# First-layer modulation prologue: dividing one quarter of the ada weight product differently between the Vector engine and the TensorEngine

A Trainium2 kernel in raw Bass, reviewed for correctness before it was run.

## The reference

~~~python
import jax, jax.numpy as jnp
from jax import lax
import numpy as np
D_MODEL = 1024
BATCH = 1
SEQ = 256
DEPTH = 2
CHUNK = 64
LEFT_CHUNKS = 8
BAND = (LEFT_CHUNKS + 1) * CHUNK
HEAD_DIM = 64
N_HEADS_A = 8
N_HEADS_C = 8
WIDTH_A = N_HEADS_A * HEAD_DIM
WIDTH_C = N_HEADS_C * HEAD_DIM
POOL_WINDOWS = (2, 4, 8, 16)
N_POOL_GROUPS = 4
POOL_GROUP_DIM = 128
WIDTH_B = N_POOL_GROUPS * POOL_GROUP_DIM
REL_CLIP = 128
N_REL = 2 * REL_CLIP + 1
N_BRANCHES = 3
D_FF = 2816
Q_BLOCK = 128
N_MOD = 9
EPS = 1e-6
NEG_INF = -1e30
SPLIT_SIZES = (WIDTH_A, WIDTH_A, WIDTH_A, WIDTH_B, WIDTH_C, WIDTH_C, WIDTH_C, N_HEADS_C, N_BRANCHES * D_MODEL)
D_IN = sum(SPLIT_SIZES)
SPLIT_POINTS = tuple(int(p) for p in np.cumsum(SPLIT_SIZES)[:-1])
def rms_norm(x, gain):
    xf = x.astype(jnp.float32)
    y = xf * lax.rsqrt(jnp.mean(xf * xf, axis=-1, keepdims=True) + EPS)
    return (y * gain.astype(jnp.float32)).astype(x.dtype)
def modulate(h, shift, scale):
    return h * (1 + scale[:, None, :]) + shift[:, None, :]
def swiglu(h, w_gate, w_up, w_down):
    return (jax.nn.silu(h @ w_gate) * (h @ w_up)) @ w_down
def chunked_relpos_attention(q, k, v, gq, gk, rel_bias):
    B, S, H, dh = q.shape
    nc = S // CHUNK
    qf = rms_norm(q, gq).astype(jnp.float32) * (dh ** -0.5)
    kf = rms_norm(k, gk).astype(jnp.float32)
    qc = qf.reshape(B, nc, CHUNK, H, dh)
    pad = ((0, 0), (LEFT_CHUNKS * CHUNK, 0), (0, 0), (0, 0))
    kp = jnp.pad(kf, pad).reshape(B, nc + LEFT_CHUNKS, CHUNK, H, dh)
    vp = jnp.pad(v, pad).reshape(B, nc + LEFT_CHUNKS, CHUNK, H, dh)
    band_idx = np.arange(nc)[:, None] + np.arange(LEFT_CHUNKS + 1)[None, :]
    kb = kp[:, band_idx].reshape(B, nc, BAND, H, dh)
    vb = vp[:, band_idx].reshape(B, nc, BAND, H, dh)
    logits = jnp.einsum('bnqhd,bnkhd->bhnqk', qc, kb)
    rel = np.arange(CHUNK)[:, None] + LEFT_CHUNKS * CHUNK - np.arange(BAND)[None, :]
    rel_idx = np.clip(rel, -REL_CLIP, REL_CLIP) + REL_CLIP
    bias = rel_bias[:, rel_idx].astype(jnp.float32)
    valid = np.repeat(band_idx >= LEFT_CHUNKS, CHUNK, axis=1)
    logits = jnp.where(valid[None, None, :, None, :], logits + bias[None, :, None], NEG_INF)
    p = jax.nn.softmax(logits, axis=-1).astype(v.dtype)
    out = jnp.einsum('bhnqk,bnkhd->bnqhd', p, vb)
    return out.reshape(B, S, H * dh)
def multiscale_pool(u, w_pool, pool_scale):
    B, S, _ = u.shape
    uf = u.astype(jnp.float32)
    cs = jnp.concatenate([jnp.zeros((B, 1, WIDTH_B), jnp.float32), jnp.cumsum(uf, axis=1)], axis=1)
    t = jnp.arange(S, dtype=jnp.float32)
    diffs = []
    for g, w in enumerate(POOL_WINDOWS):
        sl = slice(g * POOL_GROUP_DIM, (g + 1) * POOL_GROUP_DIM)
        csg = cs[:, :, sl]
        upper = csg[:, 1:]
        lower = jnp.pad(csg[:, :S + 1 - w], ((0, 0), (w - 1, 0), (0, 0)))
        count = jnp.minimum(t + 1, float(w))[None, :, None]
        diffs.append((upper - lower) / count - uf[:, :, sl])
    d = jnp.stack(diffs, axis=2).astype(u.dtype)
    y = jnp.einsum('bsgc,gce->bsge', d, w_pool).reshape(B, S, WIDTH_B)
    return y * pool_scale
def forgetting_attention(q, k, v, gq, gk, f_logit):
    B, S, H, dh = q.shape
    qf = rms_norm(q, gq).astype(jnp.float32) * (dh ** -0.5)
    kf = rms_norm(k, gk).astype(jnp.float32)
    cum_logf = jnp.cumsum(jax.nn.log_sigmoid(f_logit.astype(jnp.float32)), axis=1)
    cum_k = cum_logf.transpose(0, 2, 1)
    kpos = jnp.arange(S)
    def block(i):
        start = i * Q_BLOCK
        qb = lax.dynamic_slice_in_dim(qf, start, Q_BLOCK, axis=1)
        cq = lax.dynamic_slice_in_dim(cum_k, start, Q_BLOCK, axis=2)
        logits = jnp.einsum('bqhd,bkhd->bhqk', qb, kf) + (cq[..., None] - cum_k[:, :, None, :])
        qpos = start + jnp.arange(Q_BLOCK)
        mask = kpos[None, :] <= qpos[:, None]
        logits = jnp.where(mask[None, None], logits, NEG_INF)
        p = jax.nn.softmax(logits, axis=-1).astype(v.dtype)
        return jnp.einsum('bhqk,bkhd->bqhd', p, v)
    out = lax.map(block, jnp.arange(S // Q_BLOCK))
    return out.transpose(1, 0, 2, 3, 4).reshape(B, S, H * dh)
def hybrid_mixer(h, w_in, qk_gain, rel_bias, forget_bias, w_pool, pool_scale, w_branch, w_out):
    B, S, _ = h.shape
    proj = h @ w_in
    qa, ka, va, ub, qc, kc, vc, f_lin, g_lin = jnp.split(proj, SPLIT_POINTS, axis=-1)
    ha = lambda t: t.reshape(B, S, N_HEADS_A, HEAD_DIM)
    hc = lambda t: t.reshape(B, S, N_HEADS_C, HEAD_DIM)
    ya = chunked_relpos_attention(ha(qa), ha(ka), ha(va), qk_gain[0], qk_gain[1], rel_bias)
    yb = multiscale_pool(ub, w_pool, pool_scale)
    yc = forgetting_attention(hc(qc), hc(kc), hc(vc), qk_gain[2], qk_gain[3], f_lin + forget_bias)
    ys = jnp.stack([ya, yb, yc], axis=2)
    branch = jnp.einsum('bsnw,nwd->bsnd', ys, w_branch)
    gates = jax.nn.sigmoid(g_lin.reshape(B, S, N_BRANCHES, D_MODEL))
    merged = jnp.sum(gates * branch, axis=2)
    return merged @ w_out
def first_inputs(seed: int = 0) -> dict:
    key = jax.random.key(seed)
    ks = jax.random.split(key, 18)
    nrm = lambda k, shape, s: jax.random.normal(k, shape, jnp.float32) * s
    return {
        "x": nrm(ks[0], (BATCH, SEQ, D_MODEL), 1.0),
        "c": nrm(ks[1], (BATCH, D_MODEL), 1.0),
        "w_ada": nrm(ks[2], (DEPTH, D_MODEL, N_MOD * D_MODEL), 0.5 * D_MODEL ** -0.5),
        "b_ada": nrm(ks[3], (DEPTH, N_MOD * D_MODEL), 0.02),
        "norm_gain": 1.0 + nrm(ks[4], (DEPTH, 3, D_MODEL), 0.05),
        "ffn_w_gate": nrm(ks[5], (DEPTH, 2, D_MODEL, D_FF), D_MODEL ** -0.5),
        "ffn_w_up": nrm(ks[6], (DEPTH, 2, D_MODEL, D_FF), D_MODEL ** -0.5),
        "ffn_w_down": nrm(ks[7], (DEPTH, 2, D_FF, D_MODEL), D_FF ** -0.5),
        "w_in": nrm(ks[8], (DEPTH, D_MODEL, D_IN), D_MODEL ** -0.5),
        "qk_gain": 1.0 + nrm(ks[9], (DEPTH, 4, HEAD_DIM), 0.05),
        "rel_bias": nrm(ks[10], (DEPTH, N_HEADS_A, N_REL), 0.5),
        "forget_bias": 1.0 + 3.0 * jax.random.uniform(ks[11], (DEPTH, N_HEADS_C), jnp.float32),
        "w_pool": nrm(ks[12], (DEPTH, N_POOL_GROUPS, POOL_GROUP_DIM, POOL_GROUP_DIM), POOL_GROUP_DIM ** -0.5),
        "pool_scale": 1.0 + nrm(ks[13], (DEPTH, WIDTH_B), 0.05),
        "w_branch": nrm(ks[14], (DEPTH, N_BRANCHES, WIDTH_A, D_MODEL), WIDTH_A ** -0.5),
        "w_out": nrm(ks[15], (DEPTH, D_MODEL, D_MODEL), D_MODEL ** -0.5),
    }
def first_block(x, c, w_ada, b_ada, norm_gain, ffn_w_gate, ffn_w_up, ffn_w_down, w_in, qk_gain,
              rel_bias, forget_bias, w_pool, pool_scale, w_branch, w_out):
    B = x.shape[0]
    c_act = jax.nn.silu(c)
    for l in range(DEPTH):
        mod = (c_act @ w_ada[l] + b_ada[l]).reshape(B, N_MOD, D_MODEL)
        h = modulate(rms_norm(x, norm_gain[l, 0]), mod[:, 0], mod[:, 1])
        x = x + 0.5 * mod[:, 2][:, None, :] * swiglu(h, ffn_w_gate[l, 0], ffn_w_up[l, 0], ffn_w_down[l, 0])
        h = modulate(rms_norm(x, norm_gain[l, 1]), mod[:, 3], mod[:, 4])
        x = x + mod[:, 5][:, None, :] * hybrid_mixer(h, w_in[l], qk_gain[l], rel_bias[l], forget_bias[l],
                                                      w_pool[l], pool_scale[l], w_branch[l], w_out[l])
        h = modulate(rms_norm(x, norm_gain[l, 2]), mod[:, 6], mod[:, 7])
        x = x + 0.5 * mod[:, 8][:, None, :] * swiglu(h, ffn_w_gate[l, 1], ffn_w_up[l, 1], ffn_w_down[l, 1])
    return x
HEADS_PER_GROUP = 8
DILATION_GROUPS = ((128, 1), (512, 4), (2048, 16))
N_GROUPS = len(DILATION_GROUPS)
N_ATTN_HEADS = N_GROUPS * HEADS_PER_GROUP
QKV_WIDTH = N_ATTN_HEADS * HEAD_DIM
ATTN_OUT = HEADS_PER_GROUP * HEAD_DIM
CONV_WIDTH = D_MODEL
CONV_K = 3
D_FF_2 = ((8 * D_MODEL // 3) + 127) // 128 * 128
IN_WIDTH = 3 * QKV_WIDTH + 3 * CONV_WIDTH + 2 * D_MODEL
NUM_BUCKETS = 32
MAX_DISTANCE = 2048
BLOCK = 128
N_SUB = 3
NEG_INF_2 = -1e30
def _t5_bucket(dist):
    exact = NUM_BUCKETS // 2
    d = np.maximum(dist, 1).astype(np.float32)
    large = exact + (np.log(d / exact) / np.log(MAX_DISTANCE / exact) * (NUM_BUCKETS - exact)).astype(np.int32)
    large = np.minimum(large, NUM_BUCKETS - 1)
    return np.where(dist < exact, dist, large).astype(np.int32)
def _rmsnorm(x, g):
    xf = x.astype(jnp.float32)
    y = xf * lax.rsqrt(jnp.mean(xf * xf, axis=-1, keepdims=True) + EPS) * g.astype(jnp.float32)
    return y.astype(x.dtype)
def _swiglu(h, w_gate, w_up, w_down):
    return (jax.nn.silu(h @ w_gate) * (h @ w_up)) @ w_down
def _causal_dwconv(u, w):
    rhs = w.astype(u.dtype).reshape(CONV_K, 1, u.shape[-1])
    return lax.conv_general_dilated(u, rhs, window_strides=(1,), padding=[(CONV_K - 1, 0)],
                                    dimension_numbers=("NWC", "WIO", "NWC"),
                                    feature_group_count=u.shape[-1])
def _dilated_window_attention(q, k, v, bias_tab, window, dilation):
    B, S, H, E = q.shape
    span = window // dilation
    L = S // dilation
    nb = -(-L // BLOCK)
    Lp = nb * BLOCK
    def to_sub(t):
        t = t.reshape(B, L, dilation, H, E)
        return jnp.pad(t, ((0, 0), (0, Lp - L), (0, 0), (0, 0), (0, 0)))
    qs, ks, vs = to_sub(q), to_sub(k), to_sub(v)
    qb = qs.reshape(B, nb, BLOCK, dilation, H, E)
    def key_blocks(t):
        tp = jnp.pad(t, ((0, 0), (BLOCK, 0), (0, 0), (0, 0), (0, 0)))
        prev = tp[:, :Lp].reshape(B, nb, BLOCK, dilation, H, E)
        cur = t.reshape(B, nb, BLOCK, dilation, H, E)
        return jnp.concatenate([prev, cur], axis=2)
    kb, vb = key_blocks(ks), key_blocks(vs)
    i = np.arange(BLOCK)[:, None]
    j = np.arange(2 * BLOCK)[None, :]
    rel = i - j + BLOCK
    band = (rel >= 0) & (rel <= span)
    first_ok = (np.arange(nb)[:, None, None] > 0) | (j[None] >= BLOCK)
    mask = jnp.asarray(band[None] & first_ok)[None, :, None, None]
    bucket = jnp.asarray(_t5_bucket(np.maximum(rel, 0) * dilation))
    bias = jnp.transpose(bias_tab[bucket].astype(jnp.float32), (2, 0, 1))
    logits = jnp.einsum("bnqrhe,bnkrhe->bnrhqk", qb, kb).astype(jnp.float32) * (HEAD_DIM ** -0.5)
    logits = jnp.where(mask, logits + bias, NEG_INF_2)
    m = jnp.max(logits, axis=-1, keepdims=True)
    p = jnp.exp(logits - m)
    s = jnp.sum(p, axis=-1)
    o = jnp.einsum("bnrhqk,bnkrhe->bnqrhe", p, vb.astype(jnp.float32))
    s_q = jnp.transpose(s, (0, 1, 4, 2, 3))
    o = o / s_q[..., None]
    lse = jnp.transpose(m[..., 0] + jnp.log(s), (0, 1, 4, 2, 3))
    o = o.reshape(B, Lp, dilation, H, E)[:, :L].reshape(B, S, H, E)
    lse = lse.reshape(B, Lp, dilation, H)[:, :L].reshape(B, S, H)
    return o, lse
def _mixer(h, w_in, conv_w, w_conv_out, w_attn_out, w_o, rel_bias):
    B, S, _ = h.shape
    u = h @ w_in
    splits = np.cumsum([QKV_WIDTH, QKV_WIDTH, QKV_WIDTH, CONV_WIDTH, CONV_WIDTH, CONV_WIDTH, D_MODEL])
    q, k, v, cb, cc, ch, g_conv, g_attn = jnp.split(u, splits, axis=-1)
    y_conv = (cb * _causal_dwconv(cc * ch, conv_w)) @ w_conv_out
    q = q.reshape(B, S, N_GROUPS, HEADS_PER_GROUP, HEAD_DIM)
    k = k.reshape(B, S, N_GROUPS, HEADS_PER_GROUP, HEAD_DIM)
    v = v.reshape(B, S, N_GROUPS, HEADS_PER_GROUP, HEAD_DIM)
    outs, lses = [], []
    for g, (window, dilation) in enumerate(DILATION_GROUPS):
        tab = rel_bias[:, g * HEADS_PER_GROUP:(g + 1) * HEADS_PER_GROUP]
        o_g, lse_g = _dilated_window_attention(q[:, :, g], k[:, :, g], v[:, :, g], tab, window, dilation)
        outs.append(o_g)
        lses.append(lse_g)
    alpha = jax.nn.softmax(jnp.stack(lses, axis=0), axis=0)
    o = jnp.sum(alpha[..., None] * jnp.stack(outs, axis=0), axis=0)
    y_attn = o.reshape(B, S, ATTN_OUT).astype(h.dtype) @ w_attn_out
    merged = jax.nn.sigmoid(g_conv) * y_conv + jax.nn.sigmoid(g_attn) * y_attn
    return merged @ w_o
def second_inputs(seed: int = 0) -> dict:
    key = jax.random.key(seed)
    ks = jax.random.split(key, 16)
    f32 = jnp.float32
    def nrm(k, shape, fan_in):
        return jax.random.normal(k, shape, f32) * (fan_in ** -0.5)
    return {
        "x": jax.random.normal(ks[0], (BATCH, SEQ, D_MODEL), f32),
        "c": jax.random.normal(ks[1], (BATCH, D_MODEL), f32),
        "ada_w": nrm(ks[2], (DEPTH, D_MODEL, N_SUB * 3 * D_MODEL), D_MODEL),
        "ada_b": 0.02 * jax.random.normal(ks[3], (DEPTH, N_SUB * 3 * D_MODEL), f32),
        "norm_g": 1.0 + 0.05 * jax.random.normal(ks[4], (DEPTH, N_SUB, D_MODEL), f32),
        "ffn_w_gate": nrm(ks[5], (DEPTH, 2, D_MODEL, D_FF_2), D_MODEL),
        "ffn_w_up": nrm(ks[6], (DEPTH, 2, D_MODEL, D_FF_2), D_MODEL),
        "ffn_w_down": nrm(ks[7], (DEPTH, 2, D_FF_2, D_MODEL), D_FF_2),
        "w_in": nrm(ks[8], (DEPTH, D_MODEL, IN_WIDTH), D_MODEL),
        "conv_w": nrm(ks[9], (DEPTH, CONV_K, CONV_WIDTH), CONV_K),
        "w_conv_out": nrm(ks[10], (DEPTH, CONV_WIDTH, D_MODEL), CONV_WIDTH),
        "w_attn_out": nrm(ks[11], (DEPTH, ATTN_OUT, D_MODEL), ATTN_OUT),
        "w_o": nrm(ks[12], (DEPTH, D_MODEL, D_MODEL), D_MODEL),
        "rel_bias": 0.5 * jax.random.normal(ks[13], (NUM_BUCKETS, N_ATTN_HEADS), f32),
        "final_g": 1.0 + 0.05 * jax.random.normal(ks[14], (D_MODEL,), f32),
    }
def second_block(x, c, ada_w, ada_b, norm_g, ffn_w_gate, ffn_w_up, ffn_w_down, w_in, conv_w,
              w_conv_out, w_attn_out, w_o, rel_bias, final_g):
    cs = jax.nn.silu(c)
    B = c.shape[0]
    for l in range(DEPTH):
        mod = (cs @ ada_w[l] + ada_b[l]).reshape(B, N_SUB, 3, D_MODEL)[:, :, :, None, :]
        h = _rmsnorm(x, norm_g[l, 0]) * (1.0 + mod[:, 0, 1]) + mod[:, 0, 0]
        x = x + 0.5 * mod[:, 0, 2] * _swiglu(h, ffn_w_gate[l, 0], ffn_w_up[l, 0], ffn_w_down[l, 0])
        h = _rmsnorm(x, norm_g[l, 1]) * (1.0 + mod[:, 1, 1]) + mod[:, 1, 0]
        x = x + mod[:, 1, 2] * _mixer(h, w_in[l], conv_w[l], w_conv_out[l], w_attn_out[l], w_o[l], rel_bias)
        h = _rmsnorm(x, norm_g[l, 2]) * (1.0 + mod[:, 2, 1]) + mod[:, 2, 0]
        x = x + 0.5 * mod[:, 2, 2] * _swiglu(h, ffn_w_gate[l, 1], ffn_w_up[l, 1], ffn_w_down[l, 1])
    return _rmsnorm(x, final_g)
def setup_inputs(seed=0):
    out = dict(first_inputs(seed))
    for name, value in second_inputs(seed + 1).items():
        if name != "x":
            out[name + "_2"] = value
    return out
def reference(
    x, c, w_ada, b_ada, norm_gain, ffn_w_gate, ffn_w_up, ffn_w_down, w_in, qk_gain, rel_bias,
    forget_bias, w_pool, pool_scale, w_branch, w_out, c_2, ada_w_2, ada_b_2, norm_g_2,
    ffn_w_gate_2, ffn_w_up_2, ffn_w_down_2, w_in_2, conv_w_2, w_conv_out_2, w_attn_out_2, w_o_2,
    rel_bias_2, final_g_2,
):
    x = first_block(
        x, c, w_ada, b_ada, norm_gain, ffn_w_gate, ffn_w_up, ffn_w_down, w_in, qk_gain,
        rel_bias, forget_bias, w_pool, pool_scale, w_branch, w_out,
    )
    return second_block(
        x, c_2, ada_w_2, ada_b_2, norm_g_2, ffn_w_gate_2, ffn_w_up_2, ffn_w_down_2, w_in_2,
        conv_w_2, w_conv_out_2, w_attn_out_2, w_o_2, rel_bias_2, final_g_2,
    )
_drawn_inputs = setup_inputs
def setup_inputs(seed=0):
    import zlib
    import numpy as np
    out = dict(_drawn_inputs(seed))
    spreads = {}
    factors = {'qk_gain': 7.405, 'pool_scale': 3.37}
    for name, (base, spread) in spreads.items():
        noise = np.random.default_rng([zlib.crc32(name.encode()), seed]).standard_normal(out[name].shape)
        drawn = base * np.exp(spread * noise) if base else spread * noise
        out[name] = __import__('jax').numpy.asarray(drawn.astype(out[name].dtype))
    for name, factor in factors.items():
        out[name] = (out[name] * factor).astype(out[name].dtype)
    return out
~~~

## The kernel before

This version passed the check below.

Parts that the change does not touch are left out, as marked.

~~~python
from contextlib import ExitStack
import numpy as np
import concourse.bass as bass
from concourse import mybir
F32 = mybir.dt.float32
F32R = mybir.dt.float32r
ALU = mybir.AluOpType
ACT = mybir.ActivationFunctionType
AX_X = mybir.AxisListType.X
P = 128
D = 1024
S = 256
TT = S // P
DEPTH = 2
D_FF = 2816
HEAD = 64
GROUPS2 = 3
REL = 257
TAB = 384
EPS = 1e-6
NEG = -1e30
POOL_W = (2, 4, 8, 16)
SLOTS = 4
RAW = 4
STAGES = [("f", ("a", "b")[layer // 2], "f")[sub] for layer in range(4) for sub in range(3)]
UNITS = {"f": 33, "a": 36, "b": 48}
BLOCKS = (512, 256, 512, 512, 512, 512)
LAST = len(BLOCKS) - 1
SIDE = 1
PARTS = tuple(c // 256 for c in BLOCKS)
# ... lines 31 to 41 left out
GATE, UP, DOWN = ffn_units()
FIRST_COL = tuple(sum(BLOCKS[:i]) for i in range(len(BLOCKS)))
A_Q, A_K, A_V, B_U, C_Q, C_K, C_V, F_LIN, G_LIN = 0, 512, 1024, 1536, 2048, 2560, 3072, 3584, 3592
COLS_A = [("u", B_U), ("gb", G_LIN + D), ("gb", G_LIN + D + 512), ("q", A_Q), ("k", A_K), ("wb", None),
          ("q", C_Q), ("k", C_K), ("v", A_V), ("v", C_V),
          ("g", G_LIN), ("g", G_LIN + 512), ("g", G_LIN + 2 * D), ("g", G_LIN + 2 * D + 512)]
G_A, WA, WC, WO_A = 20, 28, 30, 32
WB = 10
TAKEN_A = [(0, 0), (1, 0), (0, 1), (1, 1), (2, 0), (2, 1), (8, 0), (8, 1), (9, 0), (9, 1),
           (10, 0), (10, 1), (11, 0), (11, 1), (12, 0), (12, 1), (13, 0), (13, 1)]
SUM_HEAD = 3
BANK_A = {0: 0, 1: 2, 2: 0, 3: 2, 4: 0, 6: 2, 7: 0, 8: 2, 9: 0, 10: 0, 11: 0, 12: 0, 13: 0}
PART_A = [0, 1, 2, 3, 4, 6, 7, 8, 9, 10, 11, 12, 13]
QK_A = (3, 4, 6, 7)
QKV2 = 1536
CONV2 = 3 * QKV2
BLOCKS_B = [("gc", CONV2 + 3 * D), ("gc", CONV2 + 3 * D + 512)] + [("v", 2 * QKV2 + 512 * i) for i in range(3)]
CHUNKS_B = ([(n, CONV2 + o + 256 * i) for i in range(4) for n, o in (("cc", D), ("ch", 2 * D))]
            + [("cb", CONV2 + 256 * i) for i in range(4)]
            + [("q", 256 * i) for i in range(6)] + [("k", QKV2 + 256 * i) for i in range(6)])
WCONV, G_B, WATTN, WO_B = 22, 38, 42, 44
TAKEN_B = [(0, 0), (1, 0), (0, 1), (1, 1), (2, 0), (2, 1), (3, 0), (3, 1), (4, 0), (4, 1),
           (5, 0), (5, 1), (6, 0), (6, 1)]
BANK_B = {0: 0, 1: 2, 2: 0, 3: 2, 4: 0, 5: 0, 6: 0}
def chunk_unit(j):
    return 10 + j if j < 12 else 14 + j
HEADS = {"a": 16, "b": 8}
TURNS = {"a": 1, "b": 3}
TURN_STEP, VALUE_STEP = {"a": 2, "b": 1}, {"a": 3, "b": 2}
HALVES_AT = {"f": ((4, 7), (10, 12), (15, 17), (20, 22), (24, 26), (28, 30)),
             "a": ((4, 5), (7, 9), (11, 13), (15, 17), (20, 22), (24, 26)),
             "b": ((4, 5), (8, 10), (14, 16), (26, 28), (30, 32), (34, 36))}
ADA_AT = {"f": {7: 0, 12: 1, 17: 2, 22: 3, 27: 4, 31: 5},
          "a": {4: 0, 8: 1, 12: 2, 16: 3, 19: 4, 29: 5},
          "b": {5: 0, 9: 1, 15: 2, 28: 3, 32: 4, 36: 5}}
TABLES_AT = {0: {12: 0, 21: 4}, 2: {12: 20, 21: 24}, 3: {12: 8, 21: 12}, 5: {12: 16, 21: 28}, 6: {12: 32, 21: 36}}
TABLES_BEFORE = {1: (0,), 4: (2,), 7: (3, 5), 10: (5, 6)}
SPLIT = {"f": (0, 1, 2, 3, 4, 5), "a": (1, 2, 3), "b": (0, 1, 2, 3, 4, 5)}
QKG, POOLS, CONVW, CVEC, PARAMS = 0, 8, 16, 64, 80
ID, UPTO, ONES, CAUSAL, CONSTS = 0, 128, 256, 384, 640
# ... lines 82 to 87 left out
def build(nc, t, out):
    ctx = ExitStack()
    with ctx:
        def sb(name, shape, dt=F32):
            return ctx.enter_context(nc.sbuf_tensor(name, shape, dt))
        def ps(name, shape):
            return ctx.enter_context(nc.psum_tensor(name, shape, F32))
        def signal(name, f=0, a=0, b=0, start=0):
            return Signal(ctx.enter_context(nc.semaphore(name)), {"f": f, "a": a, "b": b}, start)
# ... lines 97 to 104 left out
        w_both = sb("w_both", [P, SLOTS, 2, 2048], F32R)
        first_w = nc.alloc_sbuf_tensor_at("first_w", [P, 4, 8, 512], F32, offset=w_both_at)
        ada_sum = sb("ada_sum", [P, 512])
        y_at = -(-nc.sbuf_base // 32) * 32
# ... lines 109 to 150 left out
        ident = const[:, ID:ID + P]
        ones = const[:, ONES:ONES + P]
        upto = const[:, UPTO:UPTO + S]
        causal = const[:, CAUSAL:CAUSAL + S]
# ... lines 155 to 330 left out
        table_store = nc.dram_tensor("table_store", (40, P, TAB), F32, kind="Internal").ap()
# ... lines 332 to 335 left out
        tables = nc.dram_tensor("tables", (40, TAB), F32, kind="Internal").ap()
# ... lines 337 to 398 left out
        first_bias = [gate_all[0:1, 0:512], temp[0:1, 0:512], gate_all[0:1, 512:1024], temp[0:1, 512:1024]]
        def first_acc(q):
            return acc[:, 512 * q:512 * q + 512]
        @block.sync
        def _(sp):
# ... lines 404 to 433 left out
            def first_load(q):
                for part in range(2):
                    sp.dma_start(first_w[:, q, 4 * part:4 * part + 4], t["first_w"][q][:, 4 * part:4 * part + 4]
                                 ).then_inc(first_landed[q][part].sem, 16)
            first_load(0)
# ... lines 439 to 461 left out
        def _(act):
# ... lines 463 to 823 left out
            def shift_out(half):
                act.wait_ge(first_done.sem, 2 * half + 1)
                activate(shift_all[:, 512 * half:512 * half + 512], first_acc(2 * half), ACT.Copy
                         ).then_inc(first_shift.sem, 1)
            root_table()
# ... lines 829 to 858 left out
        def _(dve):
# ... lines 860 to 1218 left out
                low(s, WO_A + 1)
                low_of_h(s, 0, 0, 4)
                low(s, WO_A + 2)
                low_of_h(s, 0, 1, 4)
                for half in range(2):
                    merge(s, 1, half, 2, WC + 1, 1, last=True)
                low(s, WO_A + 3)
                low(s + 1, 0)
                for half in range(2):
                    low_of_h(s, 1, half, 4)
            def mixer_b(s):
                l = (s // 3) % 2
                def conv(i):
                    dve.wait_ge(conv_in.sem, conv_in.at(s, 4))
                    if i:
                        dve.wait_ge(conv_split.sem, conv_split.at(s, i))
                    for tap in range(3):
                        for a in range(2):
                            d = 2 * i + a
                            dst = temp[:, S * a:S * a + S]
                            u = conv_u()[:, d, tap:tap + S]
                            first = CONVW + 24 * l + 8 * tap + d
                            w = params[:, first:first + 1]
                            if tap == 0:
                                ins = nc.vector.tensor_scalar(dst, u, w, None, ALU.mult)
                            else:
                                ins = fused(out=dst, in0=u, scalar=w, in1=dst, op0=ALU.mult, op1=ALU.add)
                        if tap < 2:
                            linked(ins)
                    ins.then_inc(conv_ready.sem, 1)
                    dve.wait_ge(conv_ready.sem, conv_ready.at(s, i + 1))
                    wait_used(s, 18 + i)
                    tensor(temp[:, 512:1024], temp[:, 0:512], bank[i][:, :], ALU.mult).then_inc(conv_times.sem, 1)
                    dve.wait_ge(conv_high.sem, conv_high.at(s, i + 1))
                    tensor(y_low[:, 2 * i:2 * i + 2, :], pairs(temp[:, 512:1024]),
                           y_high[:, 2 * i:2 * i + 2, :].bitcast(F32), ALU.subtract).then_inc(conv_split.sem, 1)
                for half in range(2):
                    low_of_h(s, 1, half)
                for k in range(4):
                    low(s, k + 4)
                begin_heads, heads = attention(s, G_B)
                wait_used(s, 0)
                nc.vector.memset(conv_u()[:, :, 0:2], 0.0)
                for k in range(4, G_B):
                    if 10 <= k < 18 and k % 2:
                        i = (k - 10) // 2
                        dve.wait_ge(copied_c.sem, copied_c.at(s, i + 1))
                        wait_used(s, k)
                        tensor(conv_u()[:, 2 * i:2 * i + 2, 2:2 + S], pairs(temp[:, 0:512]),
                               pairs(bank[(k - 10) % 4][:, :]), ALU.mult).then_inc(conv_in.sem, 1)
                    if 18 <= k < 22:
                        conv(k - 18)
                    if k == WCONV + 3:
                        dve.wait_ge(taken.sem, taken.at(s, TAKEN_B.index((1, 1)) + 1))
                        for tt in range(TT):
                            for half in range(2):
                                merge(s, tt, half, 0, WCONV + 3, 1, first=True)
                    if k < G_B - 1:
                        low(s, k + 4)
                    scale_ready(s, k)
                begin_heads()
                heads()
                dve.wait_ge(gates_ready.sem, gates_ready.at(s, 1))
                for half in range(2):
                    merge(s, 0, half, 1, WATTN + 1, 1, last=True)
                low_of_h(s, 0, 0, 4)
                low(s, WO_B + 2)
                low_of_h(s, 0, 1, 4)
                for half in range(2):
                    merge(s, 1, half, 1, WATTN + 1, 1, last=True)
                low(s, WO_B + 3)
                low(s + 1, 0)
                for half in range(2):
                    low_of_h(s, 1, half, 4)
            first_steps = [0]
            def first_sum(q, tiles):
                w, to = first_w[:, q], tiles[0]
                for k in tiles:
                    if k % 4 == 0:
                        dve.wait_ge(first_landed[q][k // 4].sem, 16)
                    if k == to:
                        ins = nc.vector.tensor_scalar(w[:, k, :], w[:, k, :], c_act[:, 0, k:k + 1], None, ALU.mult)
                    else:
                        dve.wait_ge(first_part.sem, first_steps[0])
                        ins = fused(out=w[:, to, :], in0=w[:, k, :], scalar=c_act[:, 0, k:k + 1], in1=w[:, to, :],
                                    op0=ALU.mult, op1=ALU.add)
                    ins.then_inc(first_part.sem, 1)
                    first_steps[0] += 1
            dve.wait_ge(const_landed.sem, 16)
            nc.vector.tensor_copy(ones_r[:, :], const[:, ONES:ONES + 1]).then_inc(ones_ready.sem, 1)
            linked(tensor(pick_sum, ident[:, 0:8], ident[:, 32:40], ALU.add))
            linked(tensor(pick_sum, pick_sum, ident[:, 64:72], ALU.add))
            tensor(pick[:, :], pick_sum, ident[:, 96:104], ALU.add).then_inc(pick_ready.sem, 1)
            dve.wait_ge(params_turned.sem, 1)
            nc.vector.tensor_copy(params[:, :], acc[:, 0:PARAMS]).then_inc(params_ready.sem, 1)
            dve.wait_ge(c_ready.sem, 1)
            nc.vector.tensor_copy(probs_t[:, 0:1024].rearrange("p (k n) -> p k n", k=8),
                                  c_act[:, 0, :].unsqueeze(2).to_broadcast([P, 8, P])).then_inc(c_spread.sem, 1)
            def first_scale(half):
                dve.wait_ge(first_done.sem, 2 * half + 2)
                g = scale_all[:, 512 * half:512 * half + 512]
                fused(out=g, in0=first_acc(2 * half + 1), scalar=1.0, in1=g, op0=ALU.add, op1=ALU.mult
                      ).then_inc(mod_ready.sem, 1)
                dve.wait_ge(mod_ready.sem, half + 1)
                dve.wait_ge(first_shift.sem, half + 1)
            first_sum(0, range(8))
            first_sum(1, range(4, 8))
            dve.wait_ge(zeros_ready.sem, 2)
            dve.wait_ge(gain_landed.sem, 16)
            for tt in range(TT):
                spread(0, tt)
            first_scale(0)
            normed_half(0, 0, 0)
            normed_half(0, 1, 0)
            low(0, 0)
            low_of_h(0, 0, 0)
            dve.wait_ge(table_landed.sem, 80)
            nc.vector.tensor_copy(tok_f[0:16, 0:P - 1], tok_f[0:16, P - 1:P].to_broadcast([16, P - 1])
                                  ).then_inc(table_ready.sem, 1)
            dve.wait_ge(params_turned.sem, 2)
            tensor(tok_f[0:24, 4 * TAB:5 * TAB], bank[3][0:24, 0:TAB], tok_f[0:24, 3 * TAB:4 * TAB], ALU.add
                   ).then_inc(table_ready.sem, 1)
            low_of_h(0, 1, 0)
            low(0, 1)
            first_sum(2, range(4, 8))
            first_sum(3, range(8))
            low(0, 2)
            first_scale(1)
            normed_half(0, 0, 1)
            normed_half(0, 1, 1)
            low_of_h(0, 0, 1)
            low(0, 3)
            low_of_h(0, 1, 1)
            for s, kind in enumerate(STAGES):
                if s:
                    begin(s)
                {"f": ffn, "a": mixer_a, "b": mixer_b}[kind](s)
            begin(12)
        @block.tensor
        def _(pe):
            mm = nc.tensor.matmul
            def triple(dst, a_h, a_l, b_h, b_l, start):
                mm(dst, a_h, b_h, start=start, stop=False, skip_group_check=True)
                mm(dst, a_h, b_l, start=False, stop=False, skip_group_check=True)
                return mm(dst, a_l, b_h, start=False, stop=True, skip_group_check=True)
            def weights(s, k, split):
                n = first_unit[s] + k
                pe.wait_ge(low_ready.sem, n + 1)
                return [w.rearrange("p (k n) -> p k n", k=split) for w in halves_of[n]]
            def block_unit(s, k, tt, dst, part=0, parts=2, fresh=False, first=0, end=None):
                split = 8 // parts
                wh, wl = weights(s, k, split)
                for kk in range(first, end or split):
                    tile = split * part + kk
                    if fresh and tile % 4 == 0:
                        pe.wait_ge(h_ready.sem, h_ready.at(s, h_count(s, tt, tile // 4)))
                    last = triple(dst, h_high[:, tile, tokens(tt)], h_low[:, tile, tokens(tt)],
                                  wh[:, kk, :], wl[:, kk, :], tile == 0)
                if end:
                    return
                if tt == 1:
                    last.then_inc(used.sem, 1)
                elif part == parts - 1:
                    last.then_inc(part_done.sem, 1)
            def channel_unit(s, k, dst, first=0, end=8):
                wh, wl = weights(s, k, 8)
                for tile in range(first, end):
                    for i in range(2):
                        c = slice(P * i, P * i + P)
                        last = triple(dst[:, S * i:S * i + S], wh[:, tile, c], wl[:, tile, c],
                                      h_high[:, tile, :], h_low[:, tile, :], tile == 0 and i == 0)
                if end == 8:
                    last.then_inc(used.sem, 1)
            def row_unit(s, k, tt, src, tiles, start=False, last=False, taken_before=None, halves=(0, 1)):
                wh, wl = weights(s, k, 2)
                for half in halves:
                    if taken_before is not None:
                        pe.wait_ge(acc_taken.sem, acc_taken.at(s, taken_before + 2 * tt + half + 1))
                    c = slice(512 * half, 512 * half + 512)
                    for kk in range(2):
                        ins = triple(acc_at(tt, half), src[:, tiles[kk], 0, tokens(tt)], src[:, tiles[kk], 1, tokens(tt)],
                                     wh[:, kk, c], wl[:, kk, c], start and kk == 0)
                    if last and (tt, half) != (1, 1):
                        ins.then_inc(acc_done.sem, 1)
                if tt == 1 and 1 in halves:
                    ins.then_inc(used.sem, 1)
            def turn_next(s):
                if s < 11:
                    for half in range(2):
                        turn_h(s + 1, 0, half)
            def turn_h(s, tt, half, merged=0):
                pe.wait_ge(normed.sem, normed.at(s, h_count(s, tt, half, merged)))
                for j in range(4):
                    last = nc.tensor.transpose(turn_bank(s, tt, half)[:, P * j:P * j + P],
                                               work[:, tt, 512 * half + P * j:512 * half + P * j + P], ident)
                last.then_inc(h_turned.sem, 1)
            def ada(s, k):
                p = ADA_AT[STAGES[s]].get(k)
                if p is None or p >= len(ada_pairs(s)):
                    return
                split = p in SPLIT[STAGES[s]]
                if split:
                    pe.wait_ge(ones_ready.sem, 1)
                    pe.wait_ge(ada_split.sem, ada_split.at(s, split_number(s, p)))
                else:
                    pe.wait_ge(ada_part.sem, ada_part.at(s, 8 * (p + 1)))
                pe.wait_ge(mod_ready.sem, mod_ready.at(s, p))
                if STAGES[s] == "f":
                    block_now = max(n for n in range(LAST + 1) if GATE[n] < k)
                    if block_now == SIDE:
                        pe.wait_ge(hidden_ready.sem, hidden_ready.at(s, 2 * block_now + 2))
                    else:
                        pe.wait_ge(silu_ready.sem, silu_ready.at(s, 2 * block_now + 2))
                if split and folded(s):
                    last = mm(ada_bank(s, p), ones_r[:, 0:1].to_broadcast([P, P]), fold_places(s, p)[2], start=True,
                              stop=True, skip_group_check=True)
                elif split:
                    high_part, low_part = ada_pieces(s, p)
                    mm(ada_bank(s, p), ones_r[:, 0:1].to_broadcast([P, P]), high_part, start=True, stop=False, skip_group_check=True)
                    last = mm(ada_bank(s, p), ones_r[:, 0:1].to_broadcast([P, P]), low_part, start=False, stop=True,
                              skip_group_check=True)
                else:
                    last = mm(ada_bank(s, p), ones, ada_sum[:, :], start=True, stop=True, skip_group_check=True)
                last.then_inc(ada_used.sem, 1)
            def mod_wait(s, p):
                pe.wait_ge(mod_ready.sem, mod_ready.at(s, min(p, len(ada_pairs(s)))))
            def first_direct(q, tiles):
                for k in tiles:
                    pe.wait_ge(first_landed[q][k // 4].sem, 16)
                    mm(first_acc(q), probs_t[:, P * k:P * k + P], first_w[:, q, k, :], start=False, stop=False,
                       skip_group_check=True)
            def first_summed(q, steps):
                pe.wait_ge(first_part.sem, steps)
                mm(first_acc(q), ones, first_w[:, q, 4 if q in (1, 2) else 0, :], start=False, stop=True, skip_group_check=True
                   ).then_inc(first_done.sem, 1)
            def ffn(s):
                def gate(n, tt, part):
                    if n and part == 0:
                        if n - 1 == SIDE:
                            pe.wait_ge(hidden_ready.sem, hidden_ready.at(s, 2 * (n - 1) + tt + 1))
                        else:
                            pe.wait_ge(silu_ready.sem, silu_ready.at(s, 2 * (n - 1) + tt + 1))
                        if tt == 1:
                            mod_wait(s, sum(k < GATE[n] for k in ADA_AT["f"]))
                    k = GATE[n] + part if s or n else 2 * part
                    block_unit(s, k, tt, bank[tt][:, :], part, 2, n == 0)
                def up(n, tt, part, first=0, end=None):
                    if n and n != SIDE and part == 0:
                        pe.wait_ge(hidden_split.sem, hidden_split.at(s, 2 * (n - 1) + tt + 1))
                    k = UP[n] + part if s or n else 2 * part + 1
                    if n == SIDE:
                        block_unit(s, k, tt, bank[tt][:, :], 1, 2)
                    else:
                        block_unit(s, k, tt, bank[2 + tt][:, :], part, 2, False, first, end)
                def turn_hidden(n, tt):
                    pe.wait_ge(hidden_ready.sem, hidden_ready.at(s, 2 * n + tt + 1))
                    if n == SIDE:
                        pe.wait_ge(hidden_split.sem, hidden_split.at(s, 2 * (n - 1) + tt + 1))
                    src = hidden_at(tt, BLOCKS[n])
                    for j in range(BLOCKS[n] // P):
                        last = nc.tensor.transpose(bank[2 + tt][:, P * j:P * j + P], src[:, P * j:P * j + P], ident)
                    last.then_inc(hidden_turned.sem, 1)
                def down(n, part, tt, halves=(0, 1)):
                    if part == 0:
                        pe.wait_ge(hidden_split.sem, hidden_split.at(s, 2 * n + tt + 1))
                    first = 4 * (n % 2) + 2 * part
                    row_unit(s, DOWN[n] + part, tt, y, (first, first + 1), start=n == 0 and part == 0,
                             last=n == LAST and part == PARTS[n] - 1, halves=halves)
                def first_block():
                    turn_h(s, 1, 0)
                    first_direct(2, range(4))
                    gate(0, 0, 0)
                    up(0, 0, 0)
                    gate(0, 1, 0)
                    first_summed(2, 16)
                    first_summed(3, 24)
                    pe.wait_ge(table_ready.sem, 2)
                    up(0, 1, 0, 0, 3)
                    turn_h(s, 0, 1)
                    up(0, 1, 0, 3)
                    gate(0, 0, 1)
                    turn_h(s, 1, 1)
                    up(0, 0, 1)
                    gate(0, 1, 1)
                    turn_hidden(0, 0)
                    up(0, 1, 1)
                def other_block():
                    gate(0, 0, 0)
                    gate(0, 0, 1)
                    up(0, 0, 0)
                    up(0, 0, 1, 0, 2)
                    turn_h(s, 1, 0)
                    up(0, 0, 1, 2, 3)
                    turn_h(s, 1, 1)
                    up(0, 0, 1, 3)
                    gate(0, 1, 0)
                    gate(0, 1, 1)
                    turn_hidden(0, 0)
                    up(0, 1, 0)
                    up(0, 1, 1)
                if s:
                    other_block()
                else:
                    first_block()
                for n in range(1, LAST + 1):
                    for part in range(PARTS[n]):
                        gate(n, 0, part)
                        if n == 1:
                            turn_hidden(0, 1)
                        gate(n, 1, part)
                    for part in range(PARTS[n]):
                        up(n, 0, part)
                        up(n, 1, part)
                        ada(s, UP[n] + part)
                    if n == LAST:
                        break
                    for part in range(PARTS[n - 1]):
                        for tt in range(TT):
                            down(n - 1, part, tt)
                        ada(s, DOWN[n - 1] + part)
                    turn_hidden(n, 0)
                    turn_hidden(n, 1)
                down(LAST - 1, 0, 0)
                turn_hidden(LAST, 0)
                down(LAST - 1, 1, 0)
                turn_hidden(LAST, 1)
                down(LAST, 0, 0)
                ada(s, DOWN[LAST])
                down(LAST, 1, 0)
                down(LAST - 1, 0, 1)
                down(LAST - 1, 1, 1)
                down(LAST, 0, 1)
                turn_next(s)
                down(LAST, 1, 1)
            def attention(s, gate_unit, between):
                kind = STAGES[s]
                groups, turns, count, ago = {"a": 1, "b": GROUPS2}[kind], TURNS[kind], HEADS[kind], VALUE_STEP[kind]
                wide = P * groups
                def score(m, half):
                    forget = m >= 8
                    h_no = m % 8
                    rows_ = slice(HEAD * (h_no % 2), HEAD * (h_no % 2) + HEAD)
                    dst = score_places(kind, m)[half]
                    w = P * (1 + half)
                    qt, kt = (8, 12) if forget else (0, 4)
                    return mm(dst[:, 0:w], proj[rows_, qt + h_no // 2, P * half:P * half + P],
                              proj[rows_, kt + h_no // 2, 0:w], start=True, stop=not forget, skip_group_check=True)
                def group_score(m, half, g):
                    first = HEAD * ((m + (g == 2)) % 2)
                    w = P * (1 + half)
                    dst = odd_scores[half] if g == 1 and m % 2 else score_places(kind, m)[half][:, g, :]
                    return mm(dst, proj[first:first + HEAD, 4 * g + m // 2, P * half:P * half + P],
                              proj[first:first + HEAD, 12 + 4 * g + m // 2, 0:w], start=True, stop=True,
                              skip_group_check=True)
                def group_scores(m):
                    for half in range(2):
                        last = [group_score(m, half, 0), group_score(m, half, 2)]
                        if m % 2 == 0:
                            last = [group_score(m, half, 1), group_score(m + 1, half, 1)]
                        last[0].then_inc(scores_done.sem, 1)
                        last[1].then_inc(scores_done.sem, 1)
                def forget_score(m, half):
                    at = slice(HEAD * (m % 2), HEAD * (m % 2) + 40)
                    w = P * (1 + half)
                    return mm(score_places(kind, m)[half][:, 0:w], pick[at, m - 8:m - 7].to_broadcast([40, P]),
                              cum_both[at, 0:w], start=False, stop=True, skip_group_check=True)
                def scores(m):
                    if kind == "b":
                        if m:
                            pe.wait_ge(logits_ready.sem, logits_ready.at(s, 2 * m))
                        group_scores(m)
                        return
                    if m % 2:
                        return
                    if m:
                        pe.wait_ge(logits_ready.sem, logits_ready.at(s, 2 * m))
                    for half in range(2):
                        last = [score(m, half), score(m + 1, half)]
                        if m >= 8:
                            last = [forget_score(m, half), forget_score(m + 1, half)]
                        last[0].then_inc(scores_done.sem, 1)
                        last[1].then_inc(scores_done.sem, 1)
                def turn(m, parts):
                    if (kind, m) == ("b", 0):
                        pe.wait_ge(qk_ready.sem, qk_ready.at(s, 12))
                    first_half, both = logit_places(kind, m)
                    for part in parts:
                        n = turns * m + part
                        if part < 2:
                            pe.wait_ge(probs_ready.sem, probs_ready.at(s, 2 * m + (part + 1 if kind == "b" else 2)))
                        if n >= 2:
                            pe.wait_ge(turned_ready.sem, turned_ready.at(s, n - 1))
                        for j, g3 in enumerate((part,) if kind == "b" else (0, 1, 2)):
                            for g in range(groups):
                                c = P * g if g3 == 0 else S * g + P * (g3 - 1)
                                d = wide * j + P * g
                                last = nc.tensor.transpose(turned[n % 2][:, d:d + P],
                                                           (both if g3 else first_half)[:, c:c + P], ident)
                        last.then_inc(turned_done.sem, 1)
                def values(m):
                    if m:
# ... lines 1620 to 1622 left out
                    for half in range(2):
                        parts = [(0, 0)] if half == 0 else [(0, 1), (1, 2)]
                        todo = [(g, kt, g3) for kt, g3 in parts for g in range(groups)]
                        for j, (g, kt, g3) in enumerate(todo):
                            for head in (m, m + 1):
                                r0 = HEAD * (head % 2)
                                c = (512 * g if kind == "b" else base) + P * (m % 8 // 2) + r0
                                p0 = wide * g3 + P * g
                                last = mm(small[r0:r0 + HEAD, S + P * half:S + P * half + P], tok[:, kt, c:c + HEAD],
                                          turned_place(kind, head)[:, p0:p0 + P], start=j == 0,
                                          stop=j == len(todo) - 1, skip_group_check=True)
                    last.then_inc(out_done.sem, 1)
                def heads():
# ... lines 1636 to 1672 left out
            def mixer_a(s):
# ... lines 1674 to 1701 left out
                for k in range(4, G_A):
# ... lines 1703 to 1711 left out
                    if k == 5:
# ... lines 1713 to 1715 left out
                        for g in range(4):
                            mm(acc[:, 512 * g:512 * g + S], tok[:, 0, 512 + P * g:512 + P * g + P],
                               proj_f[:, 384 * g:384 * g + S], start=True, stop=False, skip_group_check=True)
                            last = mm(acc[:, 512 * g + P:512 * g + S], tok[:, 1, 512 + P * g:512 + P * g + P],
                                      proj_f[:, 384 * g + S:384 * g + S + P], start=False, stop=True,
                                      skip_group_check=True)
                        last.then_inc(pool_d_done.sem, 1)
                    if k == 6:
                        for g in range(4):
                            pe.wait_ge(pool_d_ready.sem, pool_d_ready.at(s, g + 1))
                            last = mm(acc[:, 512 * g + S:512 * g + 2 * S], proj_f[:, 1536 + P * g:1536 + P * g + P],
                                      proj[:, 8 + g, :], start=True, stop=True, skip_group_check=True)
                        last.then_inc(pool_y_done.sem, 1)
                    if k in (8, 10, 14, 16):
# ... lines 1730 to 1746 left out
                    if k == 18:
                        pe.wait_ge(logf_ready.sem, logf_ready.at(s, 1))
                        mm(acc[:, S + 32:S + 40], upto[:, 0:P], logf[:, 0, 0:8], start=True, stop=True,
                           skip_group_check=True)
                        mm(acc[:, S + 40:S + 48], upto[:, P:S], logf[:, 0, 0:8], start=True, stop=False,
                           skip_group_check=True)
                        mm(acc[:, S + 40:S + 48], upto[:, 0:P], logf[:, 1, 0:8], start=False, stop=True,
                           skip_group_check=True).then_inc(cum_done.sem, 1)
                        mm(acc[0:104, 0:S], logf[:, 0, 0:104], upto, start=True, stop=False, skip_group_check=True)
                        mm(acc[0:104, P:S], logf[:, 1, 0:104], upto[:, 0:P], start=False, stop=True,
                           skip_group_check=True).then_inc(cum_done.sem, 1)
                    if k < G_A - 1:
                        ada(s, k)
# ... lines 1760 to 1867 left out
            pe.wait_ge(table_landed.sem, 80)
            mm(bank[3][0:24, 0:TAB], tok_f[0:32, TAB:TAB + 24], tok_f[0:32, 2 * TAB:3 * TAB], start=True, stop=True
               ).then_inc(params_turned.sem, 1)
            pe.wait_ge(c_spread.sem, 1)
            pe.wait_ge(bias_row_landed.sem, 32)
            def first_seeds(q):
                mm(first_acc(q), ones[0:1, :], first_bias[q], start=True, stop=False, skip_group_check=True)
            first_seeds(0)
            first_seeds(1)
            first_direct(1, range(4))
            first_summed(0, 8)
            first_summed(1, 12)
            first_seeds(2)
            first_seeds(3)
# ... lines 1882 to 1909 left out
def kernel(**inputs):
# ... lines 1911 to 1917 left out
    arrays = {
# ... lines 1919 to 1930 left out
        "rows": row(qk_gains, a["pool_scale"], a["conv_w_2"], a["c"], a["c_2"]),
        "first_w": a["w_ada"][0, :, 0:2 * D].reshape(8, P, 2, 2, 512).transpose(3, 2, 1, 0, 4).reshape(4, P, 8, 512).copy(),
        "ffn_first": np.stack([a[n].reshape(-1, D, D_FF)[0, :, 0:512].reshape(2, 4, P, 512).transpose(0, 2, 1, 3)
                               for n in ("ffn_w_gate", "ffn_w_up")], 1).reshape(4, P, 4, 512).copy(),
# ... lines 1935 to 1943 left out
    tensors = {n: nc.dram_tensor(f"in_{n}", v.shape, F32, kind="ExternalInput").ap() for n, v in arrays.items()}
    out = nc.dram_tensor("out_0", (1, S, D), F32, kind="ExternalOutput").ap()
# ... lines 1946 to 1949 left out
~~~

## The change

The first shift and scale vectors come from four 512-column quarters of `first_w`. Together they are contracted with `c_act` partly by a running sum on the Vector engine and partly by direct matmuls against the spread `c_act` in `probs_t`. The change takes tiles 0 and 1 of quarter 3 off the Vector engine and gives them to the TensorEngine through `first_direct(3, range(2))`. The Vector sum then covers tiles 2 to 7 and gathers in tile 2, so `first_summed` picks tile 2 for that quarter and waits for 22 steps. The aim is two fewer Vector instructions on the way to the second half of the modulation.

~~~diff
--- before.py
+++ after.py
@@ -1340,9 +1340,9 @@
                    ).then_inc(table_ready.sem, 1)
             low_of_h(0, 1, 0)
             low(0, 1)
             first_sum(2, range(4, 8))
-            first_sum(3, range(8))
+            first_sum(3, range(2, 8))
             low(0, 2)
             first_scale(1)
             normed_half(0, 0, 1)
             normed_half(0, 1, 1)
@@ -1448,9 +1448,9 @@
                     mm(first_acc(q), probs_t[:, P * k:P * k + P], first_w[:, q, k, :], start=False, stop=False,
                        skip_group_check=True)
             def first_summed(q, steps):
                 pe.wait_ge(first_part.sem, steps)
-                mm(first_acc(q), ones, first_w[:, q, 4 if q in (1, 2) else 0, :], start=False, stop=True, skip_group_check=True
+                mm(first_acc(q), ones, first_w[:, q, (0, 4, 4, 2)[q], :], start=False, stop=True, skip_group_check=True
                    ).then_inc(first_done.sem, 1)
             def ffn(s):
                 def gate(n, tt, part):
                     if n and part == 0:
@@ -1490,9 +1490,10 @@
                     gate(0, 0, 0)
                     up(0, 0, 0)
                     gate(0, 1, 0)
                     first_summed(2, 16)
-                    first_summed(3, 24)
+                    first_direct(3, range(2))
+                    first_summed(3, 22)
                     pe.wait_ge(table_ready.sem, 2)
                     up(0, 1, 0, 0, 3)
                     turn_h(s, 0, 1)
                     up(0, 1, 0, 3)
~~~

## The check

The check is the build for the chip, then a run in the instruction-level simulator with its race detector on. The run must end, and the outputs must be finite and agree with the reference within bounds. The ways it can end:

A. it passes
B. a data race: two accesses to the same memory (SBUF, PSUM or DRAM) that nothing orders, a PSUM bank conflict among them
C. a semaphore race: a wait that different increments can meet, or an increment or clear that is not ordered with a wait and can change what the wait sees
D. deadlock or hang: instructions wait on each other for ever, whether the build finds the cycle, the simulator stops, or the run times out
E. NaN or inf turns up in an output or on the way
F. wrong values: finite, but they differ from the reference by more than the check allows
G. a read of memory that was never written or still holds another tile's data, or an access out of bounds
H. the build refuses the kernel: no space, an operand or instruction that the hardware rules do not allow, or a check of the builder such as low-precision accumulation
I. the chip stops the program with an error

## The review, before the run

**Landing of `first_w[:, 3]` (highest risk).** `first_load(q)` brings each quarter in as two DMAs. Part 0 writes tiles 0–3 and signals `first_landed[q][0]`; part 1 writes tiles 4–7 and signals `first_landed[q][1]`. In `first_sum` the Vector engine waits only under `if k % 4 == 0`.

The old calls were `range(8)` and `range(4, 8)`. Each starts on a multiple of four, so each part's wait came before the first read of that part.

With `range(2, 8)`, the trips for quarter 3 run as follows:

- k=2: 2 % 4 is 2, so there is no landing wait. `tensor_scalar` reads and overwrites `w[:, 2, :]` in place.
- k=3: no landing wait, only `first_part` ≥ 17. It reads `w[:, 3, :]` and updates tile 2.
- k=4: waits for `first_landed[3][1]`, which is the other DMA.
- k=5 to 7: covered by that wait.

The Vector engine therefore never waits on `first_landed[3][0]`, although tiles 2 and 3 are written by that DMA.

**Search for another order.**

- `first_sum(2, range(4, 8))`, just before, waits on `first_landed[2][1]`, a different transfer.
- `first_scale(0)` waits on `first_done` ≥ 2, which comes from quarters 0 and 1.
- `low_of_h(0, 1, 0)` and `low(0, 1)` concern the turned h and weight unit 1. Nothing shown makes them depend on quarter 3.
- The new TensorEngine wait in `first_direct(3, range(2))` is on the right semaphore. It is on another engine and comes after `first_summed(2, 16)`, and nothing passes it to the Vector engine before k=2.
- Issue order on the sync queue does not help. The Trainium skill (DMA: Bandwidth & Descriptors) says that completion is not FIFO per issuing engine and that only the full semaphore increment shows that the data has landed.

The DMA write of tiles 2 and 3 is thus unordered with the Vector reads, and with the in-place write of tile 2. If the DMA lands late, raw weights replace the scaled tile 2, or k=3 reads bytes never written. If it lands early, the values are right but the pair is still unordered for a race detector.

**Step counts, safe.** 8 + 4 + 4 = 16 steps precede quarter 3, and six more make 22. `first_summed(2, 16)` and `first_summed(3, 22)` match. The internal waits use the running `first_steps[0]`.

**Gathering tile, safe.** `(0, 4, 4, 2)[q]` equals `tiles[0]` of each call. Every tile of quarter 3 is counted once: 0–1 direct, 2–7 summed.

**PSUM, safe.** `first_seeds(3)` opens `first_acc(3)` with `start=True`. The two direct matmuls and the summed one use `start=False`, all in program order on one engine. Each quarter is 512 fp32 wide, one bank, so no other group's start clears its bits.

**`probs_t`, safe as far as shown.** `first_direct(2, range(4))` already reads columns 0 to 511 after `c_spread`. The new reads are columns 0 to 255, three `block_unit` calls later. No writer in the excerpt falls between, though ACT's early code is hidden.

**Reuse of `first_w` as `w_both` slots, safe.** The direct reads precede `first_summed(3, ...)` on the TensorEngine. Its `first_done` increment therefore still marks the last read of slot 3.

**Deadlock, none found.** The new wait is on a DMA whose data the TensorEngine needed, through `first_part`, at the same point before.

**Shapes and numerics.** The direct matmuls have the same form and dtype as those of quarters 1 and 2.

The place that deserves the least trust is `if k % 4 == 0` in `first_sum` when `tiles` starts at 2. Only a hidden wait in the unseen code could cover it.

Chances: A 6%, B 83%, C 1%, D 1%, E 3%, F 1%, G 4%, H 0.5%, I 0.5%.

Forecast: B

## The result

The version failed with a data race.

~~~text
RaceCondition: Single-core race (core 0)
READ(first_w_50) without proper synchronization with prior op WRITE(first_w_50) that updates first_landed3_0 to 16, but this READ only waited on first_landed3_0 >= 0. The prior op is SDMA packets on HWDGE queue of SP (qSPDynamicHW) engines 0,1,2,3,4,5,6,7,8,9,10,11,12,13,14,15 (#11 on engine 0).
Prior Instruction I-72 :  SP DMACopy out=[dt.float32@first_w_50_set+12288:[[16384, 128], [1, 2048]]] in=[dt.float32@in_first_w_set+1572864:[[4096, 128], [1, 2048]]] queue=qSPDynamicHW mode=Copy oob_is_err=True cce_op=AluOpType.bypass single_packet=False ant_dge_precooked=True  update:S[first_landed3_0]+=16
Current Instruction I-4854 : DVE TensorScalarPtr out=[dt.float32@first_w_50_set+13312:[[16384, 128], [1, 512]]] in=[dt.float32@first_w_50_set+13312:[[16384, 128], [1, 512]], dt.float32@c_act_set+2:[[16, 128], [1, 1]]] op0=AluOpType.mult reverse0=False op1=AluOpType.bypass reverse1=False apply_transpose=False is_tensor_scalar_addr=False is_scalar_tensor_tensor=False is_tensor_tensor_scan=False negate_second_output=False  update:S[first_part]++1
~~~

## The repair

A later version passed the same check. Against the failing version:

~~~diff
--- before.py
+++ after.py
@@ -1288,19 +1288,19 @@
                     merge(s, 1, half, 1, WATTN + 1, 1, last=True)
                 low(s, WO_B + 3)
                 low(s + 1, 0)
                 for half in range(2):
                     low_of_h(s, 1, half, 4)
             first_steps = [0]
             def first_sum(q, tiles):
                 w, to = first_w[:, q], tiles[0]
                 for k in tiles:
-                    if k % 4 == 0:
+                    if k % 4 == 0 or k == to:
                         dve.wait_ge(first_landed[q][k // 4].sem, 16)
                     if k == to:
                         ins = nc.vector.tensor_scalar(w[:, k, :], w[:, k, :], c_act[:, 0, k:k + 1], None, ALU.mult)
                     else:
                         dve.wait_ge(first_part.sem, first_steps[0])
                         ins = fused(out=w[:, to, :], in0=w[:, k, :], scalar=c_act[:, 0, k:k + 1], in1=w[:, to, :],
                                     op0=ALU.mult, op1=ALU.add)
                     ins.then_inc(first_part.sem, 1)
                     first_steps[0] += 1
@@ -1316,38 +1316,38 @@
                                   c_act[:, 0, :].unsqueeze(2).to_broadcast([P, 8, P])).then_inc(c_spread.sem, 1)
             def first_scale(half):
                 dve.wait_ge(first_done.sem, 2 * half + 2)
                 g = scale_all[:, 512 * half:512 * half + 512]
                 fused(out=g, in0=first_acc(2 * half + 1), scalar=1.0, in1=g, op0=ALU.add, op1=ALU.mult
                       ).then_inc(mod_ready.sem, 1)
                 dve.wait_ge(mod_ready.sem, half + 1)
                 dve.wait_ge(first_shift.sem, half + 1)
             first_sum(0, range(8))
+            dve.wait_ge(table_landed.sem, 80)
+            nc.vector.tensor_copy(tok_f[0:16, 0:P - 1], tok_f[0:16, P - 1:P].to_broadcast([16, P - 1])
+                                  ).then_inc(table_ready.sem, 1)
+            dve.wait_ge(params_turned.sem, 2)
+            tensor(tok_f[0:24, 4 * TAB:5 * TAB], bank[3][0:24, 0:TAB], tok_f[0:24, 3 * TAB:4 * TAB], ALU.add
+                   ).then_inc(table_ready.sem, 1)
             first_sum(1, range(4, 8))
             dve.wait_ge(zeros_ready.sem, 2)
             dve.wait_ge(gain_landed.sem, 16)
             for tt in range(TT):
                 spread(0, tt)
             first_scale(0)
             normed_half(0, 0, 0)
             normed_half(0, 1, 0)
             low(0, 0)
             low_of_h(0, 0, 0)
-            dve.wait_ge(table_landed.sem, 80)
-            nc.vector.tensor_copy(tok_f[0:16, 0:P - 1], tok_f[0:16, P - 1:P].to_broadcast([16, P - 1])
-                                  ).then_inc(table_ready.sem, 1)
-            dve.wait_ge(params_turned.sem, 2)
-            tensor(tok_f[0:24, 4 * TAB:5 * TAB], bank[3][0:24, 0:TAB], tok_f[0:24, 3 * TAB:4 * TAB], ALU.add
-                   ).then_inc(table_ready.sem, 1)
             low_of_h(0, 1, 0)
             low(0, 1)
             first_sum(2, range(4, 8))
-            first_sum(3, range(2, 8))
+            first_sum(3, range(1, 8))
             low(0, 2)
             first_scale(1)
             normed_half(0, 0, 1)
             normed_half(0, 1, 1)
             low_of_h(0, 0, 1)
             low(0, 3)
             low_of_h(0, 1, 1)
             for s, kind in enumerate(STAGES):
                 if s:
@@ -1443,19 +1443,19 @@
             def mod_wait(s, p):
                 pe.wait_ge(mod_ready.sem, mod_ready.at(s, min(p, len(ada_pairs(s)))))
             def first_direct(q, tiles):
                 for k in tiles:
                     pe.wait_ge(first_landed[q][k // 4].sem, 16)
                     mm(first_acc(q), probs_t[:, P * k:P * k + P], first_w[:, q, k, :], start=False, stop=False,
                        skip_group_check=True)
             def first_summed(q, steps):
                 pe.wait_ge(first_part.sem, steps)
-                mm(first_acc(q), ones, first_w[:, q, (0, 4, 4, 2)[q], :], start=False, stop=True, skip_group_check=True
+                mm(first_acc(q), ones, first_w[:, q, (0, 4, 4, 1)[q], :], start=False, stop=True, skip_group_check=True
                    ).then_inc(first_done.sem, 1)
             def ffn(s):
                 def gate(n, tt, part):
                     if n and part == 0:
                         if n - 1 == SIDE:
                             pe.wait_ge(hidden_ready.sem, hidden_ready.at(s, 2 * (n - 1) + tt + 1))
                         else:
                             pe.wait_ge(silu_ready.sem, silu_ready.at(s, 2 * (n - 1) + tt + 1))
                         if tt == 1:
@@ -1485,20 +1485,20 @@
                     row_unit(s, DOWN[n] + part, tt, y, (first, first + 1), start=n == 0 and part == 0,
                              last=n == LAST and part == PARTS[n] - 1, halves=halves)
                 def first_block():
                     turn_h(s, 1, 0)
                     first_direct(2, range(4))
                     gate(0, 0, 0)
                     up(0, 0, 0)
                     gate(0, 1, 0)
                     first_summed(2, 16)
-                    first_direct(3, range(2))
-                    first_summed(3, 22)
+                    first_direct(3, range(1))
+                    first_summed(3, 23)
                     pe.wait_ge(table_ready.sem, 2)
                     up(0, 1, 0, 0, 3)
                     turn_h(s, 0, 1)
                     up(0, 1, 0, 3)
                     gate(0, 0, 1)
                     turn_h(s, 1, 1)
                     up(0, 0, 1)
                     gate(0, 1, 1)
                     turn_hidden(0, 0)
~~~

## Which parts matter

Each of these was run through the same check:

- only the part of the repair at lines 1297 to 1297 (from `if k % 4 == 0:`) of the failing version: passed the check
- only the part of the repair at lines 1325 to 1325 (from `first_sum(1, range(4, 8))`) of the failing version: failed with a data race ("RaceCondition: Single-core race (core 0) / READ(tok) without proper synchronization with prior op WRITE(tok) which is DVE instruction #32, but this READ is only synchronized with DVE instructions through #29. The current op is SDMA packets on HWDGE queue of Activation (qActDynamicHW) engines 0,1,2,3,4,5,6,7 (#8 on engine 0). / Prior Instruction I-4843 : DVE TensorCopy wait:S[table_landed]>=80 out=[dt.float32@tok_set:[[3072, 16], [1, 127]]] in=[dt.float32@tok_set+127:[[3072, 16], [0, 127]]]  update:S[table_ready]++1")
- only the part of the repair at lines 1335 to 1340 (from `dve.wait_ge(table_landed.sem, 80)`) of the failing version: failed with a data race, as before
- only the part of the repair at lines 1344 to 1344 (from `first_sum(3, range(2, 8))`) of the failing version: failed with a data race, as before
- only the part of the repair at lines 1452 to 1452 (from `mm(first_acc(q), ones, first_w[:, q, (0, 4, 4, 2)[q], :], start=False,`) of the failing version: failed with a data race, as before
- only the part of the repair at lines 1494 to 1495 (from `first_direct(3, range(2))`) of the failing version: failed with a data race, as before

## Why

**The fault.** `first_sum` waits for a DMA only under `if k % 4 == 0:`. That condition stands for "the first tile of a landed part", because `first_load` brings each quarter in as two DMAs: tiles 0–3 signal `first_landed[q][0]` and tiles 4–7 signal `first_landed[q][1]`. It covers every read only when the range starts at 0 or 4. The old calls were `range(8)` and `range(4, 8)`, so it held by coincidence of the arguments.

The change calls `first_sum(3, range(2, 8))`. At k=2, 2 % 4 is 2, so no wait is issued, and `tensor_scalar` reads and overwrites `w[:, 2, :]`. At k=3 the only wait is on `first_part`. The first landing wait comes at k=4, for `first_landed[3][1]`, which is the other DMA. In this call the Vector engine never waits on `first_landed[3][0]`.

**The message, by arithmetic.** One partition of `first_w` holds 4 × 8 × 512 = 16384 elements, and one quarter holds 4096. Quarter 3 starts at 3 × 4096 = 12288, and the prior DMA writes `first_w_50_set+12288` for 2048 elements, which is tiles 0–3. Tile 2 starts at 12288 + 2 × 512 = 13312, the address of the flagged `TensorScalarPtr`. Its scalar operand, `c_act_set+2`, is `c_act[:, 0, 2:3]`. The flagged instruction is therefore the k=2 trip of quarter 3. The tool's words "only waited on first_landed3_0 >= 0" mean that no wait on that semaphore reaches it.

The new `first_direct(3, range(2))` does wait on `first_landed[3][0]`, but on the TensorEngine. Nothing carries that wait to the Vector engine before k=2.

**The repair.** The line `if k % 4 == 0 or k == to:` adds a wait on `first_landed[q][k // 4]` at the first tile of any range. At k=2 that is `first_landed[3][0]` ≥ 16. It stands before the read and in-place write of tile 2, and it also covers tile 3 and the accumulations into tile 2. This orders the accesses and does not merely quiet the checker. Alone it passed the check, with `range(2, 8)`, tile 2 and 22 steps left as they were.

**The rest of the repair is separate.** `first_sum(3, range(1, 8))`, the `(0, 4, 4, 1)[q]` selector, and `first_direct(3, range(1))` with 23 steps move the split by one tile. Each of these parts alone failed with a data race, as before. Starting at 1 still skips the wait, since 1 % 4 is 1.

The move of the `table_landed` block to an earlier place is also unrelated. Its deletion alone failed as before. Its insertion alone failed with a different race, on `tok`. There the block stands twice, so `table_ready` gets four increments where two were meant. That fits a reader that was let go before the later copy, but the reader's wait is left out and this is an inference.

**Not settled.** The evidence does not say whether the values would have been right with the race detector off. The k=3 read has the same lack of order, but the message shown reports only the k=2 access.

## On a chip

It could do harm on a chip: the Trainium skill (DMA: Bandwidth & Descriptors) says that completion is not FIFO per issuing engine and that only the full semaphore count shows that the data has landed, so a late part 0 would give the Vector engine stale tiles or overwrite its scaled tile 2. By then the Vector engine has done much earlier work, so the data may usually be in place and the fault may stay hidden. No chip run is shown.

## The review in hindsight

The review forecast B and named the cause. The deciding step was to walk `first_sum(3, range(2, 8))` trip by trip instead of accepting the range as a smaller version of the old one: "k=2: 2 % 4 is 2, so there is no landing wait." It then looked for any other order, and rejected the new wait in `first_direct(3, range(2))` because that wait is on another engine.

The run of the condition line alone bears out the lines it marked safe: the 22 steps, tile 2 as the gathering tile and the PSUM flags all passed unchanged.

At least one conclusion rests on code left out: for the reuse of `first_w` under `w_both`, it argued that `first_done` marks the last read, while the writes that would have to wait for it are not printed. The result does not contradict it.

## What to carry to other kernels

When the arguments of a loop change, re-evaluate every wait placed inside it under a modulo or "first of a block" condition, because a range that starts mid-block can skip it. A safer form also waits on the first trip, as `k == to` does here. A wait on the same semaphore by another engine orders nothing for this one unless a later signal carries it across. When an instruction block is moved, the deletion and the insertion belong together: here, the insertion without the deletion failed with a race of its own, while the deletion alone showed only the original race.
